# A change to a kernel

A Trainium2 kernel in Tile. Each change is traced through the code before it is run; then its result is given, and at the end why.

## The inputs

From the reference program:

~~~python
D_MODEL = 1024
BATCH = 1
SEQ = 2048
DEPTH = 1
DEC_BATCH = 8
DEC_SEQ = 4
PAST_LEN = 16384
PAGE_SIZE = 128
N_META = 16
D_MIX = D_MODEL
LRU_WIDTH = D_MIX // 2
LRU_HEADS = 8
LRU_HEAD_DIM = LRU_WIDTH // LRU_HEADS
LRU_C = 8.0
CONV_K = 4
SSD_INNER = D_MIX - LRU_WIDTH
SSD_HEAD_DIM = 64
SSD_HEADS = SSD_INNER // SSD_HEAD_DIM
SSD_GROUPS = 2
SSD_STATE = 128
SSD_CONV_DIM = SSD_INNER + 2 * SSD_GROUPS * SSD_STATE
SSD_CHUNK = 128
D_FF = 3 * D_MODEL
FFN_CONV_K = 3
P_IN = 2 * LRU_WIDTH + SSD_INNER + SSD_CONV_DIM + SSD_HEADS
EPS = 1e-6
kernel_name = "hymba_rglru_ssd_convffn_step"
_first_inputs = setup_inputs
_narrow_inputs = setup_inputs
~~~

The reference program's inputs, by name, type and shape:

~~~text
x_prompt: float32 [1, 2048, 1024]
x_sample: float32 [8, 4, 1024]
state_lru_conv: float32 [1, 8, 3, 512]
state_lru_h: float32 [1, 8, 512]
state_ssd_conv: float32 [1, 8, 3, 1024]
state_ssd: float32 [1, 8, 8, 64, 128]
state_ffn_conv: float32 [1, 8, 2, 6144]
meta_tokens: float32 [16, 1024]
norm_mix: float32 [1, 1024]
w_in: float32 [1, 1024, 2568]
lru_conv_w: float32 [1, 4, 512]
lru_conv_b: float32 [1, 512]
lru_wa: float32 [1, 8, 64, 64]
lru_ba: float32 [1, 512]
lru_wx: float32 [1, 8, 64, 64]
lru_bx: float32 [1, 512]
lru_a_param: float32 [1, 512]
lru_out_norm: float32 [1, 512]
ssd_conv_w: float32 [1, 4, 1024]
ssd_conv_b: float32 [1, 1024]
ssd_dt_bias: float32 [1, 8]
ssd_a_log: float32 [1, 8]
ssd_d: float32 [1, 8]
ssd_out_norm: float32 [1, 512]
w_out: float32 [1, 1024, 1024]
norm_ffn: float32 [1, 1024]
ffn_w_up: float32 [1, 1024, 6144]
ffn_conv_w: float32 [1, 3, 6144]
ffn_conv_b: float32 [1, 6144]
ffn_w_down: float32 [1, 3072, 1024]
norm_final: float32 [1024]
~~~

## The kernel

This version passes the check below.

~~~python
import contextlib
import math
import concourse.bass as bass
import concourse.tile as tile
from concourse import mybir
F32 = mybir.dt.float32
F32R = mybir.dt.float32r
BF16 = mybir.dt.bfloat16
AF = mybir.ActivationFunctionType
ALU = mybir.AluOpType
MUL, ADD, SUB, MAX = ALU.mult, ALU.add, ALU.subtract, ALU.max
PSUM = bass.MemoryType.PSUM
DRAM = bass.MemoryType.DRAM
P = 128
D = 1024
NS, NSS, NM = 8, 4, 16
SROWS = NS * NSS
MISC = SROWS + NM
NT = 16
EPS = 1e-6
GC1 = 0.044715
GC0 = math.sqrt(2.0 / math.pi)
PLAN_A = [["m", 0, 1], [2, 3, 4], [5, 6, 7], [8, 9, 10], [11, 12, 13], [14, 15]]
PLAN_B = [["m", 0, 1, 2, 3], [4, 5, 6, 7], [8, 9, 10, 11], [12, 13, 14, 15]]
NMAX = 384
SMALL = [("lcw", (4, 4)), ("lcb", (4,)), ("scw", (8, 4)), ("scb", (8,)), ("ba", (4,)), ("bx", (4,)), ("apar", (4,)), ("lon", (4,)), ("son", (4,)), ("dvec", (4,)), ("dtb", (8,)), ("alog", (8,)), ("st_lh", (4, 8)), ("st_lc", (4, 8, 3)), ("st_sc", (8, 8, 3)), ("w_dt", (8, 8)), ("U", (128,)), ("M1", (128,)), ("ones", (128,)), ("wa", (4, 128)), ("wx", (4, 128))]
SMALL_W = sum(math.prod(z) for _, z in SMALL)
NFMAX = 546
AHEAD = 2
START = len(PLAN_A[0])
START2 = 3 * START
GT_BUFS = 2
class Bag:
    pass
def build(tc, i, o):
    nc = tc.nc
    V, A, G, PE = nc.vector, nc.scalar, nc.gpsimd, nc.tensor
    ld = nc.sync.dma_start
    prog = []
    with contextlib.ExitStack() as es:
        es.enter_context(tc.manual_schedule(engines={mybir.EngineType.PE}))
        cp = es.enter_context(tc.tile_pool(name="const", bufs=1))
        wp = es.enter_context(tc.tile_pool(name="w", bufs=3))
        pp = es.enter_context(tc.tile_pool(name="ps", bufs=2, space=PSUM))
        hp = es.enter_context(tc.tile_pool(name="h", bufs=1))
        dp = es.enter_context(tc.tile_pool(name="scr", bufs=1, space=DRAM))
        phase = es.enter_context(contextlib.ExitStack())
        ident = cp.tile([P, P], F32, name="ident", tag="ident")
        gain = cp.tile([P, D], F32, name="gain", tag="gain")
        neghalf = cp.tile([P, 1], F32, name="neghalf", tag="neghalf")
        x2d = [dp.tile([P, D], F32, name=f"x2_{t}", tag=f"x2_{t}") for t in range(NT)]
        x2m = dp.tile([SROWS + 2, D], F32, name="x2_m", tag="x2_m")
        def psum(tag):
            return pp.tile([P, 512], F32, name=tag, tag=tag)
        def load_w(src):
            raw = wp.tile([P, 1024], F32, name="wraw", tag="wraw", bufs=2)
            ld(raw, src)
            return raw
        def split_w(raw):
            hi = wp.tile([P, 1024], F32R, name="whi", tag="whi")
            lo = wp.tile([P, 1024], F32R, name="wlo", tag="wlo")
            A.activation(hi, raw, AF.Copy)
            V.tensor_tensor(lo, raw, hi.bitcast(F32), op=SUB)
            return hi, lo, raw
        def mm3(ps, pairs):
            n = len(pairs)
            for k, ((lh, ll), (rh, rl)) in enumerate(pairs):
                PE.matmul(ps, lh, rh, start=(k == 0), stop=False)
                PE.matmul(ps, lh, rl, start=False, stop=False)
                PE.matmul(ps, ll, rh, start=False, stop=(k == n - 1))
        def group_mm(ps, w, h, n0, n1):
            mm3(ps[:, :n1 - n0], [((w[0][:, c * P:(c + 1) * P], w[1][:, c * P:(c + 1) * P]),
                                   (h[0][:, c, n0:n1], h[1][:, c, n0:n1])) for c in range(8)])
        def tile_mm(ps, w2, yh, yl, ks, off, T):
            prs = []
            for j, k in enumerate(ks):
                wh, wl, _ = w2[j // 2]
                ws = slice((j % 2) * 512, (j % 2) * 512 + 512)
                prs.append(((yh[:, k, off:off + T], yl[:, k, off:off + T]), (wh[:, ws], wl[:, ws])))
            mm3(ps[:T, :], prs)
        def rstd_tile():
            return hp.tile([P, 1], F32, name="rstd", tag="rstd", bufs=8)
        def sum_squares(x, rows, width):
            ss = hp.tile([P, 1], F32, name="nss", tag="nss", bufs=8)
            junk = hp.tile([P, D], BF16, name="junk", tag="junk", bufs=1)
            A.activation(junk[:rows, :width], x, AF.Square, accum_out=ss[:rows])
            return ss
        def rstd_of(ss, rows, width):
            r = rstd_tile()
            G.tensor_scalar(r[:rows], ss[:rows], 1.0 / width, EPS, op0=MUL, op1=ADD)
            G.tensor_tensor(r[:rows], r[:rows], neghalf[:rows], op=ALU.pow)
            return r
        class Normed:
            def __init__(self, tiles):
                self.tiles = tiles
                self.h = None
                self.x = {}
            def alloc(self):
                if self.h is None:
                    self.h = [hp.tile([P, 8, NFMAX], F32R, name=nm, tag=nm) for nm in ("hhi", "hlo")]
            def norm(self, q, also=None):
                src, off, rows = self.tiles[q]
                x = hp.tile([P, D], F32, name="x", tag="x", bufs=3)
                v = src()
                if v[1]:
                    ld(x[:rows], v[0])
                    if also:
                        also()
                    y = x
                else:
                    y = v[0]
                r = rstd_of(sum_squares(y[:rows], rows, D), rows, D)
                V.scalar_tensor_tensor(x[:rows], y[:rows], r[:rows], gain[:rows], op0=MUL, op1=MUL)
                self.x[q] = x
            def turn(self, q, half):
                self.alloc()
                x = self.x[q]
                _, off, rows = self.tiles[q]
                hhi, hlo = self.h
                c0 = 4 * half
                ps = psum("tr")
                for c in range(4):
                    PE.transpose(ps[:, c * rows:(c + 1) * rows], x[:rows, (c0 + c) * P:(c0 + c + 1) * P],
                                 ident[:rows, :rows])
                pv = ps[:, 0:4 * rows].rearrange("p (c t) -> p c t", c=4)
                hv = hhi[:, c0:c0 + 4, off:off + rows]
                A.activation(hv, pv, AF.Copy)
                V.tensor_tensor(hlo[:, c0:c0 + 4, off:off + rows], pv, hv.bitcast(F32), op=SUB)
        def add(fn, *srcs):
            prog.append((fn, srcs))
        def weave(main, side):
            for k, (fn, srcs) in enumerate(main):
                add(fn, *srcs)
                for task in side.get(k, ()):
                    add(task)
            assert all(k < len(main) for k in side)
        k = Bag()
        for nm, v in list(locals().items()):
            if nm != "k":
                setattr(k, nm, v)
        h_b = Normed(b_tiles(k, 0, None))
        phase_a(k, h_b)
        phase_b(k, h_b)
        flat = [s for fn, srcs in prog for s in srcs]
        raws, split, used = [], [], 0
        for n, (fn, srcs) in enumerate(prog):
            if n < START:
                fn()
                continue
            ahead = AHEAD if n >= START2 else 0
            while len(raws) < min(len(flat), used + len(srcs) + AHEAD):
                raws.append(load_w(flat[len(raws)]))
            while len(split) < min(len(flat), used + len(srcs) + ahead):
                split.append(split_w(raws[len(split)]))
            ws = split[used:used + len(srcs)]
            used += len(srcs)
            fn(*ws)
def b_tiles(k, si, acc):
    tiles, off = [], 0
    for q, t in enumerate(PLAN_B[si]):
        rows = SROWS + 2 if t == "m" else P
        if acc is None:
            tiles.append((lambda t=t: (k.x2m if t == "m" else k.x2d[t], True), off, rows))
        else:
            tiles.append((lambda q=q: (acc[q][1], False), off, rows))
        off += rows
    return tiles
def softplus_small(k, pool, x, n):
    V, A = k.V, k.A
    def t(nm):
        return pool.tile([P, n], F32, name=nm, tag="sp_" + nm + str(n), bufs=1)
    ax, e, s, s2, p = t("ax"), t("e"), t("s"), t("s2"), t("p")
    V.scalar_tensor_tensor(ax, x, -1.0, x, op0=MUL, op1=MAX)
    A.activation(e, ax, AF.Exp, scale=-1.0)
    V.tensor_scalar(s, e, 2.0, None, op0=ADD)
    V.reciprocal(s, s)
    V.tensor_tensor(s, s, e, op=MUL)
    V.tensor_tensor(s2, s, s, op=MUL)
    V.tensor_scalar(p, s2, 1.0 / 17, None, op0=MUL)
    for d in (15, 13, 11, 9, 7, 5, 3):
        V.scalar_tensor_tensor(p, p, 1.0 / d, s2, op0=ADD, op1=MUL)
    V.scalar_tensor_tensor(p, p, 1.0, s, op0=ADD, op1=MUL)
    V.tensor_scalar(ax, x, 0.0, None, op0=MAX)
    V.scalar_tensor_tensor(x, p, 2.0, ax, op0=MUL, op1=ADD)
G0 = 7 * NS
W0 = G0 + 3
def g7(z):
    return z[:, 0:G0].rearrange("p (b k) -> p b k", k=7)
def s4(z):
    return z.rearrange("p (b k) -> p b k", k=NSS)
def v8(z):
    return z.rearrange("p (h d) -> p h d", h=8)
def phase_a(k, h_b):
    V, A, G, PE, ld, i, o, psum, ident = k.V, k.A, k.G, k.PE, k.ld, k.i, k.o, k.psum, k.ident
    add, gain = k.add, k.gain
    c = {}
    E = Bag()
    def x_src(t):
        return i["x_misc"] if t == "m" else i["x_p"][t * P:(t + 1) * P, :]
    def columns(si):
        cols, off = [], 0
        for t in PLAN_A[si]:
            rows = MISC if t == "m" else P
            cols.append((t, off, rows))
            off += rows
        return cols, off
    norms = [k.Normed([(lambda t=t: (x_src(t), True), off, rows) for t, off, rows in columns(si)[0]])
             for si in range(len(PLAN_A))] + [h_b]
    def begin():
        ld(ident, i["ident"])
        ld(gain, i["gmix"])
    def setup():
        ca = k.phase.enter_context(k.tc.tile_pool(name="ca", bufs=1))
        sp = k.phase.enter_context(k.tc.tile_pool(name="sa", bufs=2))
        E.ca, E.sp = ca, sp
        packed = ca.tile([P, SMALL_W], F32, name="packed", tag="packed")
        ld(packed, i["small"])
        pos = 0
        for nm, shp in SMALL:
            w = math.prod(shp)
            v = packed[:, pos:pos + w]
            if len(shp) == 2:
                v = v.rearrange("p (a b) -> p a b", a=shp[0])
            elif len(shp) == 3:
                v = v.rearrange("p (a b c) -> p a b c", a=shp[0], b=shp[1])
            c[nm] = v
            pos += w
        for nm, shp in (("Um", [MISC, MISC]), ("M1m", [MISC, MISC]), ("bmask", [MISC, 9]), ("sel", [40, 8])):
            c[nm] = ca.tile(shp, F32, name=nm, tag=nm)
            ld(c[nm], i[nm])
        for nm, shp, dt in (("wdt", [P, 8, 40], F32R), ("k2", [P, 4], F32), ("nk2", [P, 4], F32), ("hc", [P, 4], F32),
                            ("o_lc", [P, 4, 9, 3], F32), ("o_lh", [P, 4, 9], F32), ("o_sc", [P, 8, 9, 3], F32),
                            ("halo", [P, 12, 3], F32)):
            c[nm] = ca.tile(shp, dt, name=nm, tag=nm)
        wdt, wraw = c["wdt"], c["w_dt"]
        zt = sp.tile([P, 8, 40], F32, name="zt", tag="R")
        G.memset(zt, 0.0)
        V.tensor_copy(wdt, zt)
        V.tensor_copy(wdt[:, :, 0:8], wraw)
        V.tensor_tensor(wdt[:, :, 32:40], wraw, wdt[:, :, 0:8].bitcast(F32), op=SUB)
        A.activation(c["alog"], c["alog"], AF.Exp)
        V.tensor_scalar(c["alog"], c["alog"], -1.0, None, op0=MUL)
        for nm, f in (("scw", 0.5), ("scb", 0.5), ("ba", 0.5), ("bx", 0.5), ("apar", -1.0)):
            V.tensor_scalar(c[nm], c[nm], f, None, op0=MUL)
        softplus_small(k, sp, c["apar"], 4)
        V.tensor_scalar(c["k2"], c["apar"], -4.0, None, op0=MUL)
        V.tensor_scalar(c["nk2"], c["apar"], 4.0, None, op0=MUL)
    G.memset(k.neghalf, -0.5)
    for q in range(len(norms[0].tiles)):
        add(lambda q=q: norms[0].norm(q, begin if q == 0 else None))
    for q in range(len(norms[0].tiles)):
        add(lambda q=q: norms[0].turn(q, 0))
        add(lambda q=q: norms[0].turn(q, 1))
    add(setup)
    for si in range(len(PLAN_A)):
        phase_a_tile(k, E, c, si, columns(si), norms[si], norms[si + 1], x_src)
    def end():
        for nm in ("o_lc", "o_lh", "o_sc"):
            ld(o[nm], c[nm])
        ld(o["o_sp"], E.S)
    add(end)
def phase_a_tile(k, E, c, si, columns, norm, norm2, x_src):
    V, A, G, PE, ld, i, o, psum, ident = k.V, k.A, k.G, k.PE, k.ld, k.i, k.o, k.psum, k.ident
    first, last = si == 0, si == len(PLAN_A) - 1
    cols, N = columns
    nt = len(cols)
    W = (W0 + N - SROWS) if first else N + 3
    NC = W - 3
    main, side = [], {}
    T_ = Bag()
    def at(slot, fn, *args):
        side.setdefault(slot, []).append(lambda: fn(*args))
    def tmp(nm, width=NMAX + 3, bufs=2, rows=P, tag=None):
        return E.sp.tile([rows, width], F32, name=nm, tag=tag or nm, bufs=bufs)
    def project(w):
        ps = psum("mm")
        k.group_mm(ps, w, norm.h, 0, N)
        return ps
    def conv(g, ps, w, b, st, st_out):
        buf = tmp("xr", bufs=3)
        if first:
            b8 = g7(buf)
            G.tensor_copy(b8[:, :, 0:3], st)
            G.memset(buf[:, G0:W0], 0.0)
            A.activation(b8[:, :, 3:7], s4(ps[:, 0:SROWS]), AF.Copy)
            A.activation(buf[:, W0:W], ps[:, SROWS:N], AF.Copy)
            G.tensor_copy(st_out[:, 0:NS, :], b8[:, :, 4:7])
        else:
            G.tensor_copy(buf[:, 0:3], c["halo"][:, g, :])
            A.activation(buf[:, 3:W], ps[:, :N], AF.Copy)
        G.tensor_copy(st_out[:, NS, :] if last else c["halo"][:, g, :], buf[:, W - 3:W])
        cv = tmp("cv", bufs=3)
        A.activation(cv[:, 3:W], buf[:, 3:W], AF.Identity, scale=w[:, 3:4], bias=b)
        for t in (2, 1, 0):
            V.scalar_tensor_tensor(cv[:, 3:W], buf[:, t:t + NC], w[:, t:t + 1], cv[:, 3:W], op0=MUL, op1=ADD)
        return cv
    def dt_main():
        hhi, hlo = norm.h
        ps = psum("mm")
        for z in range(8):
            PE.matmul(ps[:40, :N], c["wdt"][:, z, :], hhi[:, z, :N], start=(z == 0), stop=False)
            PE.matmul(ps[:40, :N], c["wdt"][:, z, :], hlo[:, z, :N], start=False, stop=(z == 7))
        T_.dtT = tmp("dtT", NMAX, rows=40, tag="gq")
        A.activation(T_.dtT[:, :N], ps[:40, :N], AF.Copy)
    def dt_turn():
        dt = T_.dt = E.sp.tile([P, 3, 8], F32, name="dt", tag="dt")
        if first:
            G.memset(dt, 0.0)
        ps = psum("yy")
        for q, (t, off, T) in enumerate(cols):
            PE.matmul(ps[:T, q * 8:(q + 1) * 8], T_.dtT[:, off:off + T], c["sel"], start=True, stop=True)
        for q, (t, off, T) in enumerate(cols):
            V.tensor_tensor(dt[:T, q, :], ps[:T, q * 8:(q + 1) * 8], c["dtb"][:T], op=ADD)
        softplus_small(k, E.sp, dt.rearrange("p a b -> p (a b)")[:, :nt * 8], nt * 8)
        T_.dtA = E.sp.tile([P, 3, 8], F32, name="dtA", tag="dtA")
        V.tensor_tensor(T_.dtA[:, :nt, :], dt[:, :nt, :], c["alog"][:, None, :].to_broadcast([P, nt, 8]), op=MUL)
    def masks(q):
        return (c["Um"], c["M1m"]) if cols[q][0] == "m" else (c["U"], c["M1"])
    def decays():
        z0 = 1 if first else 0
        n = (nt - z0) * 8
        dA = T_.dtA[:, z0:nt, :].rearrange("p a b -> p (a b)")
        ps = psum("yy")
        for z, m in enumerate((c["U"], c["M1"], c["ones"])):
            PE.matmul(ps[:, z * n:(z + 1) * n], m, dA, start=True, stop=True)
        ex = tmp("ex", 72)
        A.activation(ex[:, 0:3 * n], ps[:, 0:3 * n], AF.Exp)
        T_.ex = {}
        for q in range(z0, nt):
            T_.ex[q] = [ex[:, z * n + (q - z0) * 8:z * n + (q - z0) * 8 + 8] for z in range(3)]
        if first:
            T = MISC
            dm = E.sp.tile([T, 9, 8], F32, name="dtm", tag="dtm", bufs=1)
            V.tensor_tensor(dm, T_.dtA[:T, 0, None, :].to_broadcast([T, 9, 8]),
                            c["bmask"][:, :, None].to_broadcast([T, 9, 8]), op=MUL)
            ps = psum("yy")
            PE.matmul(ps[:T, 0:8], c["Um"], T_.dtA[:T, 0, :], start=True, stop=True)
            PE.matmul(ps[:T, 8:16], c["M1m"], T_.dtA[:T, 0, :], start=True, stop=True)
            PE.matmul(ps[:, 16:88], c["ones"][:T, :], dm.rearrange("p a b -> p (a b)"), start=True, stop=True)
            ex = tmp("exm", 88, bufs=1)
            A.activation(ex[:T, 0:16], ps[:T, 0:16], AF.Exp)
            A.activation(ex[:, 16:88], ps[:, 16:88], AF.Exp)
            T_.ex[0] = [ex[:T, 0:8], ex[:T, 8:16], ex[:, 16:88]]
    T_.L = {}
    def make_R(q):
        T = cols[q][2]
        R = T_.L[q] = tmp("R", 8 * P)
        G.tensor_tensor(R[:T, 0:8 * T].rearrange("p (h t) -> p h t", h=8),
                        masks(q)[0][:, None, :].to_broadcast([T, 8, T]),
                        T_.dtA[:T, q, :, None].to_broadcast([T, 8, T]), op=MUL)
    def seg(q):
        T = cols[q][2]
        R = T_.L[q]
        for g in range(2):
            gs = slice(g * 4 * T, (g + 1) * 4 * T)
            ps = psum("sg")
            PE.matmul(ps[:T, 0:4 * T], masks(q)[1], R[:T, gs], start=True, stop=True)
            A.activation(R[:T, gs], ps[:T, 0:4 * T], AF.Exp)
    T_.xbc = []
    def xbc_main(j):
        def fn(w):
            cv = conv(4 + j, project(w), c["scw"][:, j, :], c["scb"][:, j:j + 1], c["st_sc"][:, j], c["o_sc"][:, j])
            th = tmp("th", bufs=3)
            A.activation(th[:, 3:W], cv[:, 3:W], AF.Tanh)
            xo = tmp(f"xbc{j}", NMAX, bufs=1)
            if first:
                V.scalar_tensor_tensor(s4(xo[:, 0:SROWS]), g7(th)[:, :, 3:7], 1.0, g7(cv)[:, :, 3:7], op0=ADD, op1=MUL)
                V.scalar_tensor_tensor(xo[:, SROWS:N], th[:, W0:W], 1.0, cv[:, W0:W], op0=ADD, op1=MUL)
            else:
                V.scalar_tensor_tensor(xo[:, :N], th[:, 3:W], 1.0, cv[:, 3:W], op0=ADD, op1=MUL)
            T_.xbc.append(xo)
        return fn
    T_.q = [Bag() for _ in cols]
    def chunk2(q):
        t, off, T = cols[q]
        Q, xbc, dt = T_.q[q], T_.xbc, T_.dt
        cs_ = slice(off, off + T)
        L3 = T_.L[q][:T, 0:8 * T].rearrange("p (h t) -> p h t", h=8)
        Q.ecs, Q.ede, Q.etot = T_.ex[q]
        psx = psum("tr")
        for j in range(4):
            PE.transpose(psx[:T, j * P:(j + 1) * P], xbc[j][:, cs_], ident)
        psg = psum("tr")
        for g in range(2):
            PE.matmul(psg[:T, g * T:(g + 1) * T], xbc[4 + g][:, cs_], xbc[6 + g][:, cs_], start=True, stop=True)
        for g in range(2):
            PE.transpose(psg[:T, 256 + g * P:256 + (g + 1) * P], xbc[4 + g][:, cs_], ident)
        Gm = E.sp.tile([P, 2, P], F32, name="Gm", tag="Gm", bufs=1)
        V.tensor_tensor(Gm[:T, :, :T], psg[:T, 0:2 * T].rearrange("p (g t) -> p g t", g=2),
                        masks(q)[0][:, None, :].to_broadcast([T, 2, T]), op=MUL)
        Q.xdt, Q.xdd, Q.bt = tmp("xdt", 512, bufs=1), tmp("xdd", 512, bufs=1), tmp("bt", 256, bufs=1)
        V.tensor_tensor(v8(Q.xdt[:T]), v8(psx[:T, :]), dt[:T, q, :, None].to_broadcast([T, 8, 64]), op=MUL)
        A.activation(Q.bt[:T], psg[:T, 256:512], AF.Copy)
        for g in range(2):
            V.tensor_tensor(L3[:, 4 * g:4 * g + 4, :], L3[:, 4 * g:4 * g + 4, :],
                            Gm[:T, g, None, :T].to_broadcast([T, 4, T]), op=MUL)
        G.tensor_tensor(v8(Q.xdd[:T]), v8(Q.xdt[:T]), Q.ede[:, :, None].to_broadcast([T, 8, 64]), op=MUL)
        Q.L3 = L3
    def gsl(g):
        return slice(256 * g, 256 * g + 256)
    def misc_blocks(b0, b1):
        t, off, T = cols[0]
        Q, xbc = T_.q[0], T_.xbc
        if b0 == 0:
            Q.psi, Q.psi2 = psum("yy"), psum("sg")
            Q.cm = []
            for g in range(2):
                cm = tmp("cm", NMAX, bufs=GT_BUFS, tag="gt").rearrange("p (b t) -> p b t", b=NS)
                Q.cm.append(cm)
                G.memset(cm, 0.0)
                for b in range(NS):
                    A.activation(cm[:, b, 4 * b:4 * b + 4], xbc[6 + g][:, off + 4 * b:off + 4 * b + 4], AF.Copy)
        for b in range(b0, b1):
            bm = tmp("bm", NMAX, rows=MISC, tag="gq")[:, 0:256]
            V.tensor_scalar(bm, Q.bt[:T], c["bmask"][:, b:b + 1], None, op0=MUL)
            psn = psum("tr")
            for g in range(2):
                PE.matmul(psn[:, gsl(g)], bm[:, g * P:(g + 1) * P], Q.xdd[:T, gsl(g)], start=True, stop=True)
            if b == NS:
                E.S = tmp("S", 512)
                V.tensor_copy(E.S, psn)
                continue
            s = tmp("sst", 512, bufs=3, tag="xo")
            ld(s, i["st_ss"][b])
            for g in range(2):
                PE.matmul((Q.psi2 if g else Q.psi)[:T, 0:256], Q.cm[g][:, b, :], s[:, gsl(g)],
                          start=(b == 0), stop=(b == NS - 1))
            tot = Q.etot[:, 8 * b:8 * b + 8]
            G.tensor_tensor(v8(s[:, :]), v8(s[:, :]), tot[:, :, None].to_broadcast([P, 8, 64]), op=MUL)
            V.tensor_tensor(s, s, psn, op=ADD)
            ld(o["o_ss"][b], s)
    def chunk3(q):
        t, off, T = cols[q]
        Q, xbc = T_.q[q], T_.xbc
        psy = psum("yy")
        for h in range(8):
            PE.matmul(psy[:T, h * 64:(h + 1) * 64], Q.L3[:, h, :], Q.xdt[:T, h * 64:(h + 1) * 64], start=True, stop=True)
        yt = Q.yt = tmp("yt", 512, bufs=1)
        if t == "m":
            for g, z in enumerate((Q.psi, Q.psi2)):
                V.tensor_tensor(yt[:T, gsl(g)].rearrange("p (h d) -> p h d", h=4), z[:T, 0:256].rearrange("p (h d) -> p h d", h=4),
                                Q.ecs[:, 4 * g:4 * g + 4, None].to_broadcast([T, 4, 64]), op=MUL)
        else:
            psi = psum("yy")
            for g in range(2):
                PE.matmul(psi[:T, gsl(g)], xbc[6 + g][:, off:off + T], E.S[:, gsl(g)], start=True, stop=True)
            V.tensor_tensor(v8(yt[:T]), v8(psi[:T, :]), Q.ecs[:, :, None].to_broadcast([T, 8, 64]), op=MUL)
        V.tensor_tensor(yt[:T], yt[:T], psy[:T, :], op=ADD)
        if t != "m":
            Q.S2 = tmp("S", 512)
            G.tensor_tensor(v8(Q.S2[:, :]), v8(E.S[:, :]), Q.etot[:, :, None].to_broadcast([P, 8, 64]), op=MUL)
    def chunk4(q):
        t, off, T = cols[q]
        Q, xbc = T_.q[q], T_.xbc
        if q == 0:
            T_.ys = E.sp.tile([P, 4, NMAX], F32, name="ys", tag="ys", bufs=1)
        if t != "m":
            psn = psum("yy")
            for g in range(2):
                PE.matmul(psn[:, gsl(g)], Q.bt[:T, g * P:(g + 1) * P], Q.xdd[:T, gsl(g)], start=True, stop=True)
            V.tensor_tensor(Q.S2, Q.S2, psn, op=ADD)
            E.S = Q.S2
        pst = psum("tr")
        for j in range(4):
            PE.transpose(pst[:, j * T:(j + 1) * T], Q.yt[:T, j * P:(j + 1) * P], ident[:T, :T])
        for j in range(4):
            V.scalar_tensor_tensor(T_.ys[:, j, off:off + T], xbc[j][:, off:off + T], c["dvec"][:, j:j + 1],
                                   pst[:, j * T:(j + 1) * T], op0=MUL, op1=ADD)
    T_.xc, T_.h = {}, []
    def lru_main(j):
        def fn(w):
            T_.xc[j] = conv(j, project(w), c["lcw"][:, j, :], c["lcb"][:, j:j + 1], c["st_lc"][:, j], c["o_lc"][:, j])
        return fn
    def lru_gates(j):
        if j == 0:
            T_.a4 = E.sp.tile([P, 4, NMAX + 3], F32, name="a4", tag="a4", bufs=1)
            T_.m4 = E.sp.tile([P, 4, NMAX + 3], F32, name="m4", tag="m4", bufs=1)
        a4, m4, xc, k2, nk2 = T_.a4, T_.m4, T_.xc[j], c["k2"][:, j:j + 1], c["nk2"][:, j:j + 1]
        xi = tmp(f"xi{j}", bufs=1)
        th, thi = tmp("th", bufs=3), tmp("th", bufs=3)
        psa, psx = psum("sg"), psum("sg")
        PE.matmul(psa[:, :NC], c["wa"][:, j, :], xc[:, 3:W], start=True, stop=True)
        PE.matmul(psx[:, :NC], c["wx"][:, j, :], xc[:, 3:W], start=True, stop=True)
        A.activation(th[:, 3:W], psa[:, :NC], AF.Tanh, scale=0.5, bias=c["ba"][:, j:j + 1])
        A.activation(thi[:, 3:W], psx[:, :NC], AF.Tanh, scale=0.5, bias=c["bx"][:, j:j + 1])
        A.activation(a4[:, j, 3:W], th[:, 3:W], AF.Exp, scale=k2, bias=k2)
        A.activation(th[:, 3:W], th[:, 3:W], AF.Tanh, scale=nk2, bias=nk2)
        V.scalar_tensor_tensor(xi[:, 3:W], thi[:, 3:W], 1.0, xc[:, 3:W], op0=ADD, op1=MUL)
        G.tensor_tensor(thi[:, 3:W], a4[:, j, 3:W], a4[:, j, 3:W], op=MUL)
        V.scalar_tensor_tensor(m4[:, j, 3:W], thi[:, 3:W], 1.0, th[:, 3:W], op0=ADD, op1=MUL)
        T_.h.append(xi)
    def lru_scan():
        a4, m4, hc = T_.a4, T_.m4, c["hc"]
        A.activation(m4[:, :, 3:W], m4[:, :, 3:W], AF.Sqrt)
        for j in range(4):
            h = T_.h[j]
            V.scalar_tensor_tensor(m4[:, j, 3:W], h[:, 3:W], 0.5, m4[:, j, 3:W], op0=MUL, op1=MUL)
            if first:
                G.memset(g7(a4[:, j])[:, :, 2:3], 0.0)
                G.tensor_copy(g7(m4[:, j])[:, :, 2:3], c["st_lh"][:, j, :, None])
                for z in (a4, m4):
                    G.memset(z[:, j, W0 - 1:W0], 0.0)
                V.tensor_tensor_scan(h[:, 2:W], a4[:, j, 2:W], m4[:, j, 2:W], 0.0, op0=MUL, op1=ADD)
                G.tensor_copy(c["o_lh"][:, j, 0:NS, None], g7(h)[:, :, 6:7])
            else:
                V.tensor_tensor_scan(h[:, 3:W], a4[:, j, 3:W], m4[:, j, 3:W], hc[:, j:j + 1], op0=MUL, op1=ADD)
            G.tensor_copy(hc[:, j:j + 1], h[:, W - 1:W])
            if last:
                G.tensor_copy(c["o_lh"][:, j, NS:NS + 1], h[:, W - 1:W])
    def finish(part, j, y, gv):
        if part == 0 and j == 0:
            T_.y = [E.sp.tile([P, 8, NMAX], F32R, name=nm, tag=nm, bufs=1) for nm in ("yhi", "ylo")]
            T_.sacc = [tmp(f"sacc{z}", NMAX, bufs=1) for z in range(2)]
        yhi, ylo = T_.y
        sacc = T_.sacc[part]
        z = 4 * part + j
        A.activation(yhi[:, z, :N], y, AF.Identity, scale=gv[:, j:j + 1])
        V.scalar_tensor_tensor(ylo[:, z, :N], y, gv[:, j:j + 1], yhi[:, z, :N].bitcast(F32), op0=MUL, op1=SUB)
        if j == 0:
            A.activation(sacc[:, :N], y, AF.Square)
        else:
            sq = tmp("gq", NMAX)
            A.activation(sq[:, :N], y, AF.Square)
            G.tensor_tensor(sacc[:, :N], sacc[:, :N], sq[:, :N], op=ADD)
    def gate_main(j):
        def fn(w):
            ps = project(w)
            gt, sq = tmp("gt", NMAX, bufs=GT_BUFS), tmp("gq", NMAX)
            T_.gt = getattr(T_, "gt", {})
            T_.gt[j] = gt
            A.activation(gt[:, :N], ps[:, :N], AF.Copy)
            A.activation(sq[:, :N], ps[:, :N], AF.Square)
            V.scalar_tensor_tensor(sq[:, :N], sq[:, :N], 1.0 / GC1, gt[:, :N], op0=ADD, op1=MUL)
            A.activation(sq[:, :N], sq[:, :N], AF.Tanh, scale=GC0 * GC1)
            V.scalar_tensor_tensor(gt[:, :N], sq[:, :N], 1.0, gt[:, :N], op0=ADD, op1=MUL)
        return fn
    def lru_out(j):
        gt, h = T_.gt[j], T_.h[j]
        if first:
            V.scalar_tensor_tensor(s4(gt[:, 0:SROWS]), s4(gt[:, 0:SROWS]), 0.5, g7(h)[:, :, 3:7], op0=MUL, op1=MUL)
            V.scalar_tensor_tensor(gt[:, SROWS:N], gt[:, SROWS:N], 0.5, h[:, W0:W], op0=MUL, op1=MUL)
        else:
            V.scalar_tensor_tensor(gt[:, :N], gt[:, :N], 0.5, h[:, 3:W], op0=MUL, op1=MUL)
        finish(0, j, gt[:, :N], c["lon"])
    def z_main(j):
        def fn(w):
            ps = project(w)
            gt, sq = tmp("gt", NMAX, bufs=GT_BUFS), tmp("gq", NMAX)
            T_.gt[j] = gt
            A.activation(gt[:, :N], ps[:, :N], AF.Copy)
            A.activation(sq[:, :N], ps[:, :N], AF.Tanh, scale=0.5)
            V.scalar_tensor_tensor(gt[:, :N], sq[:, :N], 1.0, gt[:, :N], op0=ADD, op1=MUL)
        return fn
    def ssd_out(j):
        y = T_.ys[:, j, :N]
        V.scalar_tensor_tensor(y, T_.gt[j][:, :N], 0.5, y, op0=MUL, op1=MUL)
        finish(1, j, y, c["son"])
    T_.rs = {}
    def out_rstd(part):
        ps = psum("yy")
        for q, (t, off, T) in enumerate(cols):
            PE.matmul(ps[:T, q:q + 1], T_.sacc[part][:, off:off + T], c["ones"][:, 0:1], start=True, stop=True)
        for q, (t, off, T) in enumerate(cols):
            r = T_.rs[part, q] = k.hp.tile([P, 1], F32, name="ors", tag="ors", bufs=8)
            V.tensor_scalar(r[:T], ps[:T, q:q + 1], 1.0 / 512, EPS, op0=MUL, op1=ADD)
            G.tensor_tensor(r[:T], r[:T], k.neghalf[:T], op=ALU.pow)
    T_.xo = {}
    def out_main(half, part, q):
        hcol = slice(half * 512, half * 512 + 512)
        def fn(*w):
            t, off, T = cols[q]
            if w:
                T_.w2 = w
            if part == 0:
                x = T_.xo[q] = tmp("xo", 512, bufs=3)
                ld(x[:T], x_src(t)[:, hcol])
            ps = psum("mm")
            k.tile_mm(ps, T_.w2, T_.y[0], T_.y[1], range(4 * part, 4 * part + 4), off, T)
            x = T_.xo[q]
            V.scalar_tensor_tensor(x[:T], ps[:T, :], T_.rs[part, q][:T], x[:T], op0=MUL, op1=ADD)
            if part == 1:
                if t == "m":
                    ld(k.x2m[0:SROWS, hcol], x[0:SROWS, :])
                    ld(k.x2m[SROWS:SROWS + 2, hcol], x[MISC - 2:MISC, :])
                else:
                    ld(k.x2d[t][:, hcol], x)
        return fn
    main.append((dt_main, ()))
    for j in range(8):
        main.append((xbc_main(j), (i["w_in"][12 + j],)))
    for j in range(4):
        main.append((lru_main(j), (i["w_in"][j],)))
    for j in range(4):
        main.append((gate_main(j), (i["w_in"][4 + j],)))
    for j in range(4):
        main.append((z_main(j), (i["w_in"][8 + j],)))
    for half in range(2):
        for part in range(2):
            for q in range(nt):
                main.append((out_main(half, part, q), () if q else tuple(i["w_out"][half, part, z] for z in range(2))))
    at(1, dt_turn)
    at(2, make_R, 0)
    at(5, decays)
    at(3, make_R, 1)
    at(6, seg, 0)
    at(8, seg, 1)
    for j in range(4):
        at(10 + j, lru_gates, j)
    at(14, lru_scan)
    for j in range(4):
        at(14 + j, lru_out, j)
    for q in range(nt):
        s0 = 10 + 3 * q
        at(s0, chunk2, q)
        if q == 0 and first:
            for z in range(3):
                at(s0 + z, misc_blocks, 3 * z, 3 * z + 3)
            at(s0 + 2, chunk3, q)
            at(s0 + 3, chunk4, q)
        else:
            at(s0 + 1, chunk3, q)
            at(s0 + 2, chunk4, q)
        if q + 2 < nt:
            at(s0 + 2, make_R, q + 2)
            at(s0 + 4, seg, q + 2)
    at(18, out_rstd, 0)
    for j in range(4):
        at(18 + j, ssd_out, j)
    at(20 + nt, out_rstd, 1)
    nn = len(norm2.tiles)
    if last:
        at(14, ld, k.gain, i["gffn"])
    for q in range(min(3, nn)):
        at(15 + q, norm2.norm, q)
    tail = len(main) - 21
    for z in range(2 * nn):
        slot = 21 + min(tail - 1, 1 + (z * (tail - 1)) // (2 * nn))
        at(slot, norm2.turn, z // 2, z % 2)
        if z % 2 and z // 2 + 3 < nn:
            at(slot, norm2.norm, z // 2 + 3)
    k.weave(main, side)
F0 = 6 * NS
UW = F0 + 2 + 512
NB = 4
NBLK = 24 // NB
def phase_b(k, h_b):
    V, A, G, PE, ld, i, o, psum = k.V, k.A, k.G, k.PE, k.ld, k.i, k.o, k.psum
    c = {}
    E = Bag()
    def setup():
        k.phase.close()
        cb = k.phase.enter_context(k.tc.tile_pool(name="cb", bufs=1))
        E.sp = k.phase.enter_context(k.tc.tile_pool(name="sb", bufs=2))
        for nm, shp in (("fcw", [P, 48, 3]), ("fcb", [P, 48]), ("st_fc", [P, 48, NS, 2]), ("gfin", [P, D]), ("sel4", [P, SROWS])):
            c[nm] = cb.tile(shp, F32, name=nm, tag=nm)
            ld(c[nm], i[nm])
        c["o_fc"] = cb.tile([P, 48, 9, 2], F32, name="o_fc", tag="o_fc")
    def tmp(nm, width, bufs):
        return E.sp.tile([P, width], F32, name=nm, tag=nm, bufs=bufs)
    k.add(setup)
    S = []
    for si in range(len(PLAN_B)):
        t = Bag()
        t.si, t.first = si, si == 0
        t.rows = [SROWS + 2 if z == "m" else P for z in PLAN_B[si]]
        t.N = sum(t.rows)
        t.W = F0 + 2 + (t.N - SROWS - 2) if t.first else t.N + 2
        t.NP = t.N - SROWS - 2 if t.first else t.N
        t.acc = []
        t.norm = h_b if t.first else k.Normed(b_tiles(k, si, t.acc))
        t.p, t.ss = {}, {}
        S.append(t)
    def load_acc(t, q):
        z = PLAN_B[t.si][q]
        x = tmp("acc", D, 9)
        ld(x[:t.rows[q]], k.x2m if z == "m" else k.x2d[z])
        t.acc.append((z, x))
    def up(t, g, tag, w):
        u = tmp("u", UW, 4)
        u6 = u[:, 0:F0].rearrange("p (b k) -> p b k", k=6)
        N, W, o_fc = t.N, t.W, c["o_fc"]
        if t.first:
            G.tensor_copy(u6[:, :, 0:2], c["st_fc"][:, g])
        else:
            G.tensor_copy(u[:, 0:2], o_fc[:, g, NS, :])
        for n0, n1 in ([(0, N)] if N <= 512 else [(0, 274), (274, N)]):
            ps = psum(tag)
            k.group_mm(ps, w, t.norm.h, n0, n1)
            if not t.first:
                A.activation(u[:, 2:W], ps[:, :N], AF.Copy)
            elif n0 == 0:
                A.activation(u6[:, :, 2:6], s4(ps[:, 0:SROWS]), AF.Copy)
                A.activation(u[:, F0:F0 + n1 - SROWS], ps[:, SROWS:n1], AF.Copy)
            else:
                A.activation(u[:, F0 + n0 - SROWS:W], ps[:, :n1 - n0], AF.Copy)
        if t.first:
            G.tensor_copy(o_fc[:, g, 0:NS, :], u6[:, :, 4:6])
        G.tensor_copy(o_fc[:, g, NS, :], u[:, W - 2:W])
        cv = tmp("c", UW, 4)
        fcw = c["fcw"]
        A.activation(cv[:, 2:W], u[:, 2:W], AF.Identity, scale=fcw[:, g, 2:3], bias=c["fcb"][:, g:g + 1])
        for z in (1, 0):
            V.scalar_tensor_tensor(cv[:, 2:W], u[:, z:z + W - 2], fcw[:, g, z:z + 1], cv[:, 2:W], op0=MUL, op1=ADD)
        return cv
    def up_g(t, kk):
        def fn(w):
            cg = up(t, kk, "mm", w)
            A.activation(cg[:, 2:t.W], cg[:, 2:t.W], AF.Gelu_apprx_tanh)
            t.cg = cg
        return fn
    def up_v(t, kk):
        def fn(w):
            cv = up(t, 24 + kk, "yy", w)
            cg, W, NP = t.cg, t.W, t.NP
            b, j = kk // NB, kk % NB
            if j == 0:
                t.p[b] = [E.sp.tile([P, NB, 512], F32R, name=nm, tag=nm, bufs=2) for nm in ("phi", "plo")]
                if t.first:
                    t.p[b].append(E.sp.tile([P, NB, SROWS], F32, name="pm", tag="pm", bufs=2))
            phi, plo = t.p[b][:2]
            p = tmp("p", 512, 2)
            if t.first:
                v6 = lambda z: z[:, 0:F0].rearrange("p (b k) -> p b k", k=6)[:, :, 2:6]
                V.tensor_tensor(s4(t.p[b][2][:, j, :]), v6(cg), v6(cv), op=MUL)
                V.tensor_tensor(p[:, :NP], cg[:, F0 + 2:W], cv[:, F0 + 2:W], op=MUL)
            else:
                V.tensor_tensor(p[:, :NP], cg[:, 2:W], cv[:, 2:W], op=MUL)
            V.tensor_copy(phi[:, j, :NP], p[:, :NP])
            V.tensor_tensor(plo[:, j, :NP], p[:, :NP], phi[:, j, :NP].bitcast(F32), op=SUB)
        return fn
    def down(t, b, half, q, off):
        def fn(*w):
            if w:
                t.w2 = w
            z, x = t.acc[q]
            ps = psum("sg")
            if z == "m":
                samples(t, b, half, ps, x)
                return
            rows = P
            k.tile_mm(ps, t.w2, t.p[b][0], t.p[b][1], range(NB), off, rows)
            xv = x[:rows, half * 512:half * 512 + 512]
            V.tensor_tensor(xv, xv, ps[:rows, :], op=ADD)
            if b == NBLK - 1:
                t.ss[q, half] = k.sum_squares(xv, rows, 512)
        return fn
    def store(t, q):
        z, x = t.acc[q]
        rows = SROWS if z == "m" else P
        ss = [t.ss[q, h] for h in range(2)]
        r = k.rstd_tile()
        G.tensor_scalar(r[:rows], ss[0][:rows], 1.0 / D, EPS, op0=MUL, op1=ADD)
        G.tensor_scalar(r[:rows], ss[1][:rows], 1.0 / D, r[:rows], op0=MUL, op1=ADD)
        G.tensor_tensor(r[:rows], r[:rows], k.neghalf[:rows], op=ALU.pow)
        dst = o["y_s"] if z == "m" else o["y_p"][z * P:(z + 1) * P, :]
        for h in range(2):
            hs = slice(h * 512, h * 512 + 512)
            V.scalar_tensor_tensor(x[:rows, hs], x[:rows, hs], r[:rows], c["gfin"][:rows, hs], op0=MUL, op1=MUL)
            ld(dst[:, hs], x[:rows, hs])
    def samples(t, b, half, ps, x):
        hs = slice(half * 512, half * 512 + 512)
        for j in range(NB):
            PE.matmul(ps[SROWS * j:SROWS * (j + 1), :], t.p[b][2][:, j, :],
                      t.w2[j // 2][2][:, (j % 2) * 512:(j % 2) * 512 + 512], start=True, stop=True)
        if b == 0:
            if half == 0:
                t.sacc = tmp("sacc", D, 1)
            V.tensor_copy(t.sacc[:, hs], ps)
        else:
            V.tensor_tensor(t.sacc[:, hs], t.sacc[:, hs], ps, op=ADD)
        if b == NBLK - 1 and half == 1:
            for h in range(2):
                hs = slice(h * 512, h * 512 + 512)
                ps = psum("sg")
                PE.matmul(ps[:SROWS, :], c["sel4"], t.sacc[:, hs], start=True, stop=True)
                V.tensor_tensor(x[:SROWS, hs], x[:SROWS, hs], ps[:SROWS, :], op=ADD)
                t.ss[0, h] = k.sum_squares(x[:SROWS, hs], SROWS, 512)
    def ups(t, b):
        r = []
        for kk in range(b * NB, (b + 1) * NB):
            r.append((up_g(t, kk), (i["w_up"][kk],)))
            r.append((up_v(t, kk), (i["w_up"][24 + kk],)))
        return r
    def downs(t, b):
        r = []
        last = len(PLAN_B[t.si]) - 1
        for half in range(2):
            off = 0
            for q, z in enumerate(PLAN_B[t.si]):
                if b == NBLK - 1 and half == 1 and q > 1:
                    r.append((lambda q=q: store(t, q - 2), ()))
                r.append((down(t, b, half, q, off),
                          () if q else tuple(i["w_down"][half, b * NB // 2 + y] for y in range(NB // 2))))
                off += 0 if z == "m" else P
        if b == NBLK - 1:
            for q in (last - 1, last):
                r.append((lambda q=q: store(t, q), ()))
        return r
    work = [(t, b) for t in S for b in range(NBLK)]
    for q in range(len(S[0].rows)):
        k.add(lambda q=q: load_acc(S[0], q))
    for fn, srcs in ups(*work[0]):
        k.add(fn, *srcs)
    for n, (t, b) in enumerate(work):
        dn = downs(t, b)
        nxt = ups(*work[n + 1]) if n + 1 < len(work) else []
        if b == NBLK - 1 and nxt:
            t2 = work[n + 1][0]
            nq, nq0 = len(t2.rows), len(t.rows)
            for z, (fn, srcs) in enumerate(dn):
                k.add(fn, *srcs)
                lo, hi = (min(2 * nq, y * 2 * nq // (2 * nq0 - 1)) for y in (z, z + 1))
                for y in range(lo, hi):
                    k.add(lambda y=y, t2=t2: t2.norm.turn(y // 2, y % 2))
                    if y % 2 and y // 2 + 3 < nq:
                        k.add(lambda y=y, t2=t2: t2.norm.norm(y // 2 + 3))
            for fn, srcs in nxt:
                k.add(fn, *srcs)
            continue
        if b == NBLK - 2 and t.si + 1 < len(S):
            t2 = S[t.si + 1]
            for q in range(len(t2.rows)):
                k.add(lambda q=q, t2=t2: load_acc(t2, q))
            for q in range(min(3, len(t2.rows))):
                k.add(lambda q=q, t2=t2: t2.norm.norm(q))
        h = len(dn) // 2
        for fn, srcs in nxt[:4] + dn[:h] + nxt[4:] + dn[h:]:
            k.add(fn, *srcs)
    k.add(lambda: ld(o["o_fc"], c["o_fc"]))
OUTS = {
    "y_p": (2048, D), "y_s": (SROWS, D), "o_lc": (P, 4, 9, 3), "o_lh": (P, 4, 9), "o_sc": (P, 8, 9, 3),
    "o_sp": (P, 512), "o_ss": (NS, P, 512), "o_fc": (P, 48, 9, 2),
}
def layout(inp):
    import numpy as np
    inp = {k: np.asarray(v) for k, v in inp.items()}
    f = np.float32
    a = {}
    def chan(v, g):
        return v.reshape((g, P) + v.shape[1:]).swapaxes(0, 1)
    a["x_p"] = inp["x_prompt"][0]
    a["x_misc"] = np.concatenate([inp["x_sample"].reshape(SROWS, D), inp["meta_tokens"]], 0)
    w_in = inp["w_in"][0]
    a["w_in"] = w_in[:, :2560].reshape(8, P, 20, P).transpose(2, 1, 0, 3).reshape(20, P, 1024)
    a["w_dt"] = w_in[:, 2560:].reshape(8, P, 8).transpose(1, 0, 2)
    a["w_up"] = inp["ffn_w_up"][0].reshape(8, P, 48, P).transpose(2, 1, 0, 3).reshape(48, P, 1024)
    a["w_down"] = inp["ffn_w_down"][0].reshape(12, 2, P, 2, 512).transpose(3, 0, 2, 1, 4).reshape(2, 12, P, 1024)
    a["w_out"] = inp["w_out"][0].reshape(2, 2, 2, P, 2, 512).transpose(4, 0, 1, 3, 2, 5).reshape(2, 2, 2, P, 1024)
    a["gmix"] = np.broadcast_to(inp["norm_mix"][0], (P, D))
    a["gffn"] = np.broadcast_to(inp["norm_ffn"][0], (P, D))
    a["gfin"] = np.broadcast_to(inp["norm_final"], (P, D))
    a["lcw"] = chan(inp["lru_conv_w"][0].T, 4)
    a["lcb"] = chan(inp["lru_conv_b"][0], 4)
    a["scw"] = chan(inp["ssd_conv_w"][0].T, 8)
    a["scb"] = chan(inp["ssd_conv_b"][0], 8)
    a["fcw"] = chan(inp["ffn_conv_w"][0].T, 48)
    a["fcb"] = chan(inp["ffn_conv_b"][0], 48)
    a["ba"] = chan(inp["lru_ba"][0], 4)
    a["bx"] = chan(inp["lru_bx"][0], 4)
    a["apar"] = chan(inp["lru_a_param"][0], 4)
    a["lon"] = chan(inp["lru_out_norm"][0], 4)
    a["son"] = chan(inp["ssd_out_norm"][0], 4)
    a["dvec"] = chan(np.repeat(inp["ssd_d"][0], 64), 4)
    a["dtb"] = np.broadcast_to(inp["ssd_dt_bias"][0], (P, 8))
    a["alog"] = np.broadcast_to(inp["ssd_a_log"][0], (P, 8))
    for nm, w in (("wa", inp["lru_wa"][0]), ("wx", inp["lru_wx"][0])):
        b = np.zeros((P, 4, P), w.dtype)
        for h in range(8):
            s = slice((h % 2) * 64, (h % 2) * 64 + 64)
            b[s, h // 2, s] = w[h]
        a[nm] = b
    a["st_lc"] = inp["state_lru_conv"][0].reshape(NS, 3, 4, P).transpose(3, 2, 0, 1)
    a["st_lh"] = inp["state_lru_h"][0].reshape(NS, 4, P).transpose(2, 1, 0)
    a["st_sc"] = inp["state_ssd_conv"][0].reshape(NS, 3, 8, P).transpose(3, 2, 0, 1)
    a["st_ss"] = inp["state_ssd"][0].reshape(NS, 512, P).transpose(0, 2, 1)
    a["st_fc"] = inp["state_ffn_conv"][0].reshape(NS, 2, 48, P).transpose(3, 2, 0, 1)
    idx = np.arange(P)
    a["ident"] = np.eye(P, dtype=f)
    a["U"] = (idx[:, None] <= idx[None, :]).astype(f)
    a["M1"] = (idx[:, None] > idx[None, :]).astype(f)
    a["ones"] = np.ones((P, P), f)
    blk = np.concatenate([np.arange(SROWS) // NSS, np.full(NM, NS)])
    same = (blk[:, None] == blk[None, :]).astype(f)
    a["Um"] = a["U"][:MISC, :MISC] * same
    a["M1m"] = a["M1"][:MISC, :MISC] * same
    a["bmask"] = (blk[:, None] == np.arange(9)[None, :]).astype(f)
    sel = np.zeros((40, 8), f)
    sel[np.arange(8), np.arange(8)] = 1
    sel[32 + np.arange(8), np.arange(8)] = 1
    a["sel"] = sel
    a["sel4"] = np.tile(np.eye(SROWS, dtype=f), (P // SROWS, 1))
    a["small"] = np.concatenate([a.pop(k).reshape(P, -1) for k, _ in SMALL], 1)
    return {k: np.ascontiguousarray(v) for k, v in a.items()}
def unlayout(r):
    import numpy as np
    def seq(z, k):
        z = np.asarray(z).reshape(P, -1, 9, k).transpose(2, 3, 1, 0).reshape(9, k, -1)
        return z[NS][None, None], z[:NS][None]
    p_lc, s_lc = seq(r["o_lc"], 3)
    p_sc, s_sc = seq(r["o_sc"], 3)
    p_fc, s_fc = seq(r["o_fc"], 2)
    lh = np.asarray(r["o_lh"]).transpose(2, 1, 0).reshape(9, 512)
    sps = np.asarray(r["o_sp"]).T.reshape(1, 1, 8, 64, P)
    sss = np.asarray(r["o_ss"]).transpose(0, 2, 1).reshape(1, NS, 8, 64, P)
    out = (np.asarray(r["y_p"])[None], np.asarray(r["y_s"]).reshape(NS, NSS, D),
           p_lc, lh[NS][None, None], p_sc, sps, p_fc, s_lc, lh[:NS][None], s_sc, sss, s_fc)
    return tuple(np.ascontiguousarray(z) for z in out)
def kernel(**inputs):
    import concourse.bacc as _bacc
    from concourse.bass_utils import run_bass_kernel_spmd as _run
    arrays = layout(inputs)
    nc = _bacc.Bacc("TRN2", target_bir_lowering=False, num_devices=1)
    i = {k: nc.dram_tensor("in_" + k, a.shape, mybir.dt.from_np(a.dtype), kind="ExternalInput").ap()
         for k, a in arrays.items()}
    o = {k: nc.dram_tensor("out_" + k, s, F32, kind="ExternalOutput").ap() for k, s in OUTS.items()}
    with tile.TileContext(nc) as tc:
        build(tc, i, o)
    r = _run(nc, [{"in_" + k: a for k, a in arrays.items()}], core_ids=[0]).results[0]
    return unlayout({k: r["out_" + k] for k in OUTS})
~~~

## The check

Each version is built for the chip and then run in the instruction-level simulator with its race detector on. The run must end, and the outputs must be finite and agree with the reference within bounds. A version can fail by a data race, a semaphore race, a deadlock, NaN or inf, wrong values, a read of memory that it has not written, or a refusal by the build. The simulator fills memory that was never written with NaN and refuses most reads of bytes that still belong to an earlier tile. Tile gives a tile its slot at its first write; tiles of one tag take their slots in the order in which the code first writes them, while other ready work may be reordered; a deadlock over slots is found when the kernel is built.

## Change 1, to the kernel above

~~~diff
--- before.py
+++ after.py
@@ -138,15 +138,21 @@
         for nm, v in list(locals().items()):
             if nm != "k":
                 setattr(k, nm, v)
+        k.tail = lambda: None
         h_b = Normed(b_tiles(k, 0, None))
         phase_a(k, h_b)
         phase_b(k, h_b)
         flat = [s for fn, srcs in prog for s in srcs]
         raws, split, used = [], [], 0
+        begin = contextlib.ExitStack()
+        order = {mybir.EngineType.DVE, mybir.EngineType.Activation, mybir.EngineType.Pool}
+        begin.enter_context(tc.manual_schedule(engines=order))
         for n, (fn, srcs) in enumerate(prog):
             if n < START:
                 fn()
                 continue
+            if n == START2:
+                begin.close()
             ahead = AHEAD if n >= START2 else 0
             while len(raws) < min(len(flat), used + len(srcs) + AHEAD):
                 raws.append(load_w(flat[len(raws)]))
@@ -154,6 +160,9 @@
                 split.append(split_w(raws[len(split)]))
             ws = split[used:used + len(srcs)]
             used += len(srcs)
+            if fn is k.tail:
+                end = es.enter_context(tc.manual_schedule(engines=order))
+                continue
             fn(*ws)
 def b_tiles(k, si, acc):
     tiles, off = [], 0
@@ -402,10 +411,10 @@
         t, off, T = cols[0]
         Q, xbc = T_.q[0], T_.xbc
         if b0 == 0:
-            Q.psi, Q.psi2 = psum("yy"), psum("sg")
+            Q.psi, Q.psi2 = psum("yy"), psum("yy")
             Q.cm = []
             for g in range(2):
-                cm = tmp("cm", NMAX, bufs=GT_BUFS, tag="gt").rearrange("p (b t) -> p b t", b=NS)
+                cm = tmp("cm", NMAX, bufs=1, tag=f"sacc{g}").rearrange("p (b t) -> p b t", b=NS)
                 Q.cm.append(cm)
                 G.memset(cm, 0.0)
                 for b in range(NS):
@@ -432,7 +441,7 @@
     def chunk3(q):
         t, off, T = cols[q]
         Q, xbc = T_.q[q], T_.xbc
-        psy = psum("yy")
+        psy = psum("sg" if t == "m" else "yy")
         for h in range(8):
             PE.matmul(psy[:T, h * 64:(h + 1) * 64], Q.L3[:, h, :], Q.xdt[:T, h * 64:(h + 1) * 64], start=True, stop=True)
         yt = Q.yt = tmp("yt", 512, bufs=1)
@@ -598,11 +607,12 @@
         for part in range(2):
             for q in range(nt):
                 main.append((out_main(half, part, q), () if q else tuple(i["w_out"][half, part, z] for z in range(2))))
+    f = int(first)
     at(1, dt_turn)
     at(2, make_R, 0)
-    at(5, decays)
+    at(5 + f, decays)
     at(3, make_R, 1)
-    at(6, seg, 0)
+    at(6 + f, seg, 0)
     at(8, seg, 1)
     for j in range(4):
         at(10 + j, lru_gates, j)
@@ -610,13 +620,13 @@
     for j in range(4):
         at(14 + j, lru_out, j)
     for q in range(nt):
-        s0 = 10 + 3 * q
+        s0 = 10 + 3 * q + (f if q else 0)
         at(s0, chunk2, q)
         if q == 0 and first:
             for z in range(3):
-                at(s0 + z, misc_blocks, 3 * z, 3 * z + 3)
-            at(s0 + 2, chunk3, q)
-            at(s0 + 3, chunk4, q)
+                at(s0 + z + 1, misc_blocks, 3 * z, 3 * z + 3)
+            at(s0 + 3, chunk3, q)
+            at(s0 + 4, chunk4, q)
         else:
             at(s0 + 1, chunk3, q)
             at(s0 + 2, chunk4, q)
@@ -787,6 +797,8 @@
         for half in range(2):
             off = 0
             for q, z in enumerate(PLAN_B[t.si]):
+                if b == NBLK - 1 and half == 1 and q == 1 and t is S[-1]:
+                    r.append((k.tail, ()))
                 if b == NBLK - 1 and half == 1 and q > 1:
                     r.append((lambda q=q: store(t, q - 2), ()))
                 r.append((down(t, b, half, q, off),
~~~

### Trace

1. The diff, hunk by hunk.
 - `build`: adds `k.tail`, an ordered region for DVE, Activation and Pool up to `n == START2`, and a second one entered when `fn is k.tail`.
 - `misc_blocks`: `Q.psi2` moves from PSUM tag "sg" to "yy"; the two `cm` tiles move from tag "gt" to "sacc0" and "sacc1", bufs=1.
 - `chunk3`: `psy` takes tag "sg" for the "m" tile.
 - `phase_a_tile` slots: with `f = int(first)`, `decays` goes to 5+f and `seg(0)` to 6+f.
 - Chunk slots: `s0` gains f for q > 0; for q == 0 in the first tile `misc_blocks`, `chunk3` and `chunk4` each move one slot later.
 - `downs`: inserts the `k.tail` marker in the last block of the last supertile, half 1, q == 1.

2. The starting region. START = len(PLAN_A[0]) = 3 and START2 = 9. Items 0..2 are norms and 3..8 are the six `turn` calls; item 9 is `setup`. `begin.close()` runs before item 9, so pools "ca" and "sa" open outside it. Inside, with ahead = 0, the split loop creates nothing. Activation squares three x tiles and then copies from "tr"; Pool makes the three rstd values; VectorE scales and subtracts. Each needs only earlier instructions, and tag "x" has 3 buffers for three tiles. Could the second "tr" bank pair block? Each is freed by the Activation and VectorE reads of its own turn, earlier in order. That closes.

3. The tail. `k.tail` is stored on a Bag instance, so `fn is k.tail` compares the same lambda. `downs` for t = S[-1], b = 5, half = 1, q = 1 appends it once; with `nxt` empty, `dn[:h] + dn[h:]` keeps the order. `continue` skips a function with no sources, and `t.w2` stays from q = 0. After it come down(1), store(0), down(2), store(1), down(3), store(2), store(3). VectorE in store waits on Pool, Pool waits on an Activation sum, and that waits on an earlier VectorE add. Tag "nss" needs 4 + 4 = 8 tiles and has 8. No cycle appears.

4. PSUM tag "yy", two banks. `psi` and `psi2` are first written at slot 11 by misc_blocks(0, 3) and last read by chunk3(0) at slot 13. Does another "yy" tile fall between in the PE order? `dt_turn` is at 1, `decays` at 6, chunk3(1) at 15, out_rstd(0) at 18. None does. chunk3(0) uses "sg" for `psy`; lru_gates(3), placed before it at slot 13, frees its two "sg" banks through Activation reads. The two accumulating groups occupy separate 2 KiB banks, so, by the Trainium skill's PSUM page on zero regions, one group's start matmul cannot clear the other's bits.

5. `cm` on "sacc0"/"sacc1". Width is NMAX = 384 = 8 * 48, the same as `sacc`. The memset and copies write at slot 11; the last PE read is b = 7 at slot 13. `T_.sacc` is first written in finish(0, 0) at slot 14, and "sacc1" in finish(1, 0) at slot 18. Tile orders the reuse after the last matmul. It closes, and the "gt" ring is lightened.

6. Tag "R", two buffers. At q = 0, `at(s0 + 2, make_R, q + 2)` puts make_R(2) at slot 12, while R(0) is last read by chunk3(0), now at slot 13. Would Pool stall in a cycle? misc_blocks(6, 9) at slot 13 also has Pool work that the PE needs through "tr". The ordered region ended at item 9, so Pool is not held in code order here; later ready Pool work can pass the waiting make_R(2), and seg(2) stands at slot 14, after chunk3(0). No forced deadlock.

7. decays and seg. For the first tile, `decays` at 6 needs `T_.dtA` from slot 1; `T_.ex` is first used at slot 10. seg(0) at 7 needs R(0) from slot 2; seg(1) stays at 8. These close.

8. Chunk slots against the readers of `ys`. Supertile 0 is ["m", 0, 1], so nt = 3, rows are 48, 128, 128 and N = 304. The new `s0 = 10 + 3 * q + (f if q else 0)` gives:
 - q = 0: chunk2 at 10, misc at 11, 12, 13, chunk3 at 13, chunk4 at 14.
 - q = 1: s0 = 14; chunk2 14, chunk3 15, chunk4 16.
 - q = 2: s0 = 17; chunk2 17, chunk3 18, chunk4 19.

 In slot 14 chunk4(0) is appended before chunk2(1), so the single-buffered `xdt`, `xdd`, `bt` and `yt` pass on in order.

9. Who reads `T_.ys`? `at(18 + j, ssd_out, j)` is unchanged, so ssd_out(0) runs at slot 18. Its line is `y = T_.ys[:, j, :N]` and then `V.scalar_tensor_tensor(y, T_.gt[j][:, :N], 0.5, y, ...)`, reading columns 0..303 of group 0. Columns 176..303 are written only by `V.scalar_tensor_tensor(T_.ys[:, j, off:off + T], ...)` in chunk4(2), with off = 176 and T = 128. Is chunk4(2) ahead of it? Formerly s0 was 16, chunk4(2) sat at 18, and it was appended before ssd_out(0). Now it is at 19. `weave` emits all of slot 18, then main item 19, then slot 19. The reader is traced first.

10. Could dependency tracking put the write first? Tile derives dependencies from traced accesses; a read traced before a write makes the write wait for the read. So no schedule repairs it. `ys` has bufs=1 and its own tag, is allocated in chunk4(0), and this is its first tile: at the read, group 0 holds columns 0..47 and 48..175 only. The other 128 columns have never been written under this tile.

11. The other groups: ssd_out(1) is at slot 19, where chunk4(2) was appended earlier, so j = 1, 2, 3 are whole. Later supertiles have f = 0, with q = 2 ending at slot 18 before ssd_out(0). The fault is confined to supertile 0, group 0. From there the unwritten values go to `yhi`, `ylo` and `sacc1`, then through the output projection and the rstd for chunk t = 1. Had the bytes been finite, the late chunk4(2) would still leave wrong values.

12. Forecast. The "yy", "sacc", "R" and ordered-region questions close. The read of `ys[:, 0, 176:304]` before its only writer is certain on every schedule and comes before any effect in the outputs. The expected first failure is a read of unwritten memory.

Verdict before the run: it reads memory that it has not written, or goes out of bounds (chance of passing: 3 in 100).

### Result

The version read memory that it had not written, or went out of bounds.

~~~text
RuntimeError: Attempt to read data for sbuf tensor ys_1215 (id: 191) accessed memory that's partially uninitialized
~~~

## Trying a fix

Steps 8 to 10 found it: the message's `ys_1215` is `T_.ys`, partially uninitialized in columns 176..303 at slot 18. A repair must put `chunk4(2)` back at slot 18; limiting `f` to q == 1 does so, without three live "gt" tiles as a later `ssd_out` would.

~~~diff
--- before.py
+++ after.py
@@ -621,5 +621,5 @@
         at(14 + j, lru_out, j)
     for q in range(nt):
-        s0 = 10 + 3 * q + (f if q else 0)
+        s0 = 10 + 3 * q + (f if q == 1 else 0)
         at(s0, chunk2, q)
         if q == 0 and first:
~~~

In the first tile, q = 1 keeps slots 14 to 16 and q = 2 returns to 16 to 18, so `chunk4(2)` is appended before `ssd_out(0)`. Slot 16 now holds `chunk4(1)` ahead of `chunk2(2)`, so `xdd` and `bt` still pass on in order. A second fault may remain in the late read of R(0) after `make_R(2)` or in the tail region, but the build likely accepted both already. Chance of passing: 90 in 100.

The patched version passed the check.

The run confirms that `chunk4(2)` ahead of `ssd_out(0)` ends the unwritten read; the patched version was not run on a chip. The patch cures the fault. It gives up the extra slot for q = 2 in the first supertile, so `chunk2(2)` now shares slot 16 with `chunk4(1)`; in the kernel before the change they stood at 16 and 15. The try's "must" was too strong: moving `ssd_out` to `18 + f + j` would also put the read after the write. That was not tried, and `z_main(2)`, main item 19, would then ask for a third "gt" tile, with `GT_BUFS = 2`, before `ssd_out(0)` in slot 19 reads the first. The kept hunks passed together; none was tested alone.

## Why change 1 failed

`weave` decides the case: it issues slots in number order and, within a slot, in append order. Before the change `chunk4(2)` and `ssd_out(0)` shared a slot, and only the chunk loop's earlier place in the code kept the write first; a shift of one slot was enough to lose that.

A chip would be harmed (not run): the gating would use whatever SBUF held, and the late write would miss `yhi`, `ylo` and `sacc1`.

The trace in hindsight. The forecast was right, and steps 8 to 10 decided it. Step 11 rightly limits the fault to group 0 of the first supertile. The patched version keeps the "yy" move, the `cm` tags, the R timing and both ordered regions, so its pass settles those doubts for the simulator. Step 6 closed partly on how far Pool work may be reordered; the pass bears it out, since `make_R(2)` at slot 12 still precedes `chunk3(0)` at 13 there.

To carry over. When a change shifts producers in a slot-based schedule, list every consumer slot that stayed fixed and compare it with the last producer of each column range, including the append order inside a shared slot.
